# A change to a kernel

A Trainium2 kernel in raw Bass. Each change is traced through the code before it is run; then its result is given, and at the end why.

## The inputs

From the reference program:

~~~python
D_MODEL = 1024
BATCH = 1
SEQ = 512
DEPTH = 1
DEC_BATCH = 8
DEC_SEQ = 4
PAST_LEN = 256
PAGE_SIZE = 128
HEAD_DIM = 64
NSA_HEADS = D_MODEL // 128
NSA_KV_HEADS = 2
DSA_HEADS = D_MODEL // 128
DSA_KV_HEADS = 2
N_NSA_KV = 6
CMP_BLOCK = 32
CMP_STRIDE = 16
CMP_HIDDEN = 2 * HEAD_DIM
SEL_BLOCK = 64
N_SEL = 16
WINDOW = 512
IDX_HEADS = 4
IDX_DIM = 64
DSA_TOPK_MAX = 256
ROPE_THETA = 10000.0
Q_BLOCK = 128
EPS = 1e-6
NEG = -1e30
FORCED_SCORE = 1e4
IN_WIDTHS = (
    NSA_HEADS * HEAD_DIM,
    N_NSA_KV * NSA_KV_HEADS * HEAD_DIM,
    NSA_HEADS * 3,
    NSA_HEADS * HEAD_DIM,
    DSA_HEADS * HEAD_DIM,
    2 * DSA_KV_HEADS * HEAD_DIM,
    IDX_HEADS * IDX_DIM,
    IDX_DIM,
    IDX_HEADS,
    DSA_HEADS * HEAD_DIM,
    2 * D_MODEL,
)
IN_TOTAL = sum(IN_WIDTHS)
kernel_name = 'nsa_dsa_gated_hybrid_step'
_drawn_inputs = setup_inputs
def setup_inputs(seed: int = 0) -> dict:
    key = jax.random.key(seed)
    ks = jax.random.split(key, 20)
    f32 = jnp.float32
    n_pages = PAST_LEN // PAGE_SIZE
    n_used = DEC_BATCH * n_pages
    n_pool = n_used + (n_used + 3) // 4
    wb = min(WINDOW, PAST_LEN)
    width = NSA_HEADS * HEAD_DIM
    def nrm(k, shape, s=1.0):
        return jax.random.normal(k, shape, f32) * s
    page_table = jax.random.permutation(ks[0], n_pool)[:n_used].reshape(DEC_BATCH, n_pages).astype(jnp.int32)
    return {
        'x_prompt': nrm(ks[1], (BATCH, SEQ, D_MODEL)),
        'x_sample': nrm(ks[2], (DEC_BATCH, DEC_SEQ, D_MODEL)),
        'cache_nsa_kv': nrm(ks[3], (DEPTH, n_pool, PAGE_SIZE, 4, NSA_KV_HEADS, HEAD_DIM)),
        'cache_dsa_kv': nrm(ks[4], (DEPTH, n_pool, PAGE_SIZE, 2, DSA_KV_HEADS, HEAD_DIM)),
        'cache_dsa_idx_k': nrm(ks[5], (DEPTH, n_pool, PAGE_SIZE, IDX_DIM)),
        'state_nsa_win_kv': nrm(ks[6], (DEPTH, DEC_BATCH, wb, 2, NSA_KV_HEADS, HEAD_DIM)),
        'page_table': page_table,
        'c_prompt': nrm(ks[7], (BATCH, D_MODEL)),
        'c_sample': nrm(ks[8], (DEC_BATCH, D_MODEL)),
        'norm_g': 1.0 + nrm(ks[9], (DEPTH, D_MODEL), 0.02),
        'w_ada': nrm(ks[10], (DEPTH, D_MODEL, 3 * D_MODEL), 0.5 * D_MODEL ** -0.5),
        'b_ada': nrm(ks[11], (DEPTH, 3 * D_MODEL), 0.01),
        'w_in': nrm(ks[12], (DEPTH, D_MODEL, IN_TOTAL), D_MODEL ** -0.5),
        'cmp_pe': nrm(ks[13], (DEPTH, 2, CMP_BLOCK, HEAD_DIM), 0.1),
        'cmp_w1': nrm(ks[14], (DEPTH, 2, CMP_BLOCK * HEAD_DIM, CMP_HIDDEN), (CMP_BLOCK * HEAD_DIM) ** -0.5),
        'cmp_w2': nrm(ks[15], (DEPTH, 2, CMP_HIDDEN, HEAD_DIM), CMP_HIDDEN ** -0.5),
        'w_up_nsa': nrm(ks[16], (DEPTH, width, D_MODEL), width ** -0.5),
        'w_up_dsa': nrm(ks[17], (DEPTH, DSA_HEADS * HEAD_DIM, D_MODEL), (DSA_HEADS * HEAD_DIM) ** -0.5),
        'w_out': nrm(ks[18], (DEPTH, D_MODEL, D_MODEL), D_MODEL ** -0.5),
        'final_g': 1.0 + nrm(ks[19], (D_MODEL,), 0.02),
    }
def setup_inputs(seed=0):
    import zlib
    import numpy as np
    out = dict(_drawn_inputs(seed))
    spreads = {}
    factors = {'cache_nsa_kv': 4.409,
     'cache_dsa_kv': 2.688,
     'cache_dsa_idx_k': 3.016,
     'norm_g': 2.921,
     'b_ada': 4.218,
     'cmp_pe': 8.0,
     'cmp_w1': 3.86,
     'cmp_w2': 3.099,
     'final_g': 2.84}
    for name, (base, spread) in spreads.items():
        noise = np.random.default_rng([zlib.crc32(name.encode()), seed]).standard_normal(out[name].shape)
        drawn = base * np.exp(spread * noise) if base else spread * noise
        out[name] = jnp.asarray(drawn.astype(out[name].dtype))
    for name, factor in factors.items():
        out[name] = (out[name] * factor).astype(out[name].dtype)
    return out
~~~

## The kernel

This version passes the check below. Parts that the changes do not touch are left out, as marked.

~~~python
# ... lines 1 to 3 stand in the diff
F32 = mybir.dt.float32
F32R = mybir.dt.float32r
I32 = mybir.dt.int32
ALU = mybir.AluOpType
ACT = mybir.ActivationFunctionType
AX = mybir.AxisListType
P = 128
D = 1024
KT = D // P
SEQ = 512
NSEQ, NEW = 8, 4
NS = NSEQ * NEW
TOK = SEQ + NS
PAST = 256
PAGE = 128
NPAGE = PAST // PAGE
NT = 5
HD = 64
TOPK_P, TOPK_S = 128, (PAST + NEW) // 4
NCP, NCS = 31, 15
R_PROMPT, R_PE, R_SAMPLE = (0, 21 * 16), (4 * 16, 25 * 16), 5 * 16
R_BASE = (0, R_SAMPLE)
# ... lines 26 to 35 left out
NQ, NKV, DQ, DKV, IQ, NZ, DZ, MG = 0, 512, 1816, 2328, 2584, 1304, 2908, 3420
T_JOBS = [(IQ, 324), (NKV, 512), (NQ, 512), (DQ, 512), (NKV + 512, 280), (DKV, 256)]
# ... lines 38 to 43 stand in the diff
G_JOBS = [("z", 0), ("z", 1)] + [(k, c) for c in range(2) for k in ("mn", "un", "md", "ud")] + [("y", 0), ("y", 1)]
JOBS = [("T", i) for i in range(6)] + G_JOBS
G_EVAC = {"z": "a", "mn": "a", "md": "a", "un": "v", "ud": "v", "y": "v"}
PIECES = [2 if k in ("un", "ud") else 4 for k, _ in JOBS]
FIRST = [sum(PIECES[:i]) for i in range(len(JOBS) + 1)]
# ... lines 49 to 102 left out
UNITS = _plan_units()
# ... lines 104 to 115 left out
LAST_OF = {owner(u): i for i, u in enumerate(UNITS) if REAL[i]}
# ... lines 117 to 122 left out
def _plan_loads():
# ... lines 124 to 127 left out
    for job, extra in ((1, [("ada", 4, 0)]), (2, []),
                       (3, [("cmpw", 0, 0), ("ada", 4, 1)]),
                       (4, [("cmpw", 1, 0), ("ada", 5, 0)]), (5, [("ada", 5, 1)])):
# ... lines 131 to 133 left out
    LOADS.append(("w", 6, 1))
# ... lines 135 to 140 stand in the diff
CACHED_BEFORE = [("w", 1, 0), ("w", 3, 0), ("cmpw", 1, 0)]
# ... lines 142 to 156 left out
    at = 0
# ... lines 158 to 165 left out
def tables():
# ... lines 167 to 177 left out
    put("mcmp", mc.reshape(P, 128))
# ... lines 179 to 185 stand in the diff
    s4, g, j, tt = p // 32, p % 32 // 16, p % 16 // 4, p % 4
# ... lines 187 to 209 left out
def spread(ap, at, n):
    dims = [list(d) for d in ap.ap]
    return bass.AP(ap.tensor, ap.offset, dims[:at] + [[0, n]] + dims[at:])
def build(nc, a, o):
    ctx = ExitStack()
    with ctx:
        def sb(name, shape, dt=F32, st=ctx):
            return st.enter_context(nc.sbuf_tensor(name, shape, dt))
        def sem(name):
            return ctx.enter_context(nc.semaphore(name))
        tab = sb("tab", [P, NTAB])
        def tb(name, rows=P):
            return tab[0:rows, TAB[name][0]:TAB[name][1]]
        ident = tb("ident")
        hT = [sb(f"hT_{n}", [P, KT, TOK], F32R) for n in ("hi", "lo")]
        stage = [sb(f"stage{i}", [P, 2048]) for i in range(SLOTS)]
# ... lines 226 to 232 stand in the diff
        gT = sb("norm_gT", [P, KT])
        norm = sb("norm_stats", [P, 32])
        stats = sb("softmax_stats", [P, 4, 8])
        pages = sb("page_row", [1, NSEQ * NPAGE], I32)
# ... lines 237 to 243 stand in the diff
        knew = [None] + [sb(f"k_new_{n}", [P, NS], F32, abc) for n in ("slc", "win", "dsa")]
        kni = sb("k_new_idx", [HD, NS], F32, abc)
# ... lines 246 to 249 left out
        V = [None] + [sb(f"v_{n}", [P, NT, P], F32, abc) for n in ("slc", "win", "dsa")]
# ... lines 251 to 254 left out
        ab = ExitStack()
        stg = sb("staging", [P, 3, NT * 512], F32, ab)
        rope_b = sb("rope_b", [P, 2, 512], F32, ab)
# ... lines 258 to 261 left out
        relu_s = sb("relu_dots_sample", [P, NKS], F32, ab)
# ... lines 263 to 268 stand in the diff
        probT = sb("probT", [P, 2, 2, SEQ], F32, c_only)
# ... lines 270 to 280 left out
        sg2 = sb("sig_d", [P, 4, TOK], F32, d)
        mt = sb("merged", [P, 4, TOK], F32, d)
        yb = sb("y", [P, NT, D], F32, d)
        fgb = sb("final_g", [P, D], F32, d)
        gateP = sb("gate_prompt", [P, D], F32, d)
# ... lines 286 to 292 left out
        pe32 = aT[0:32, P:2 * P]
# ... lines 294 to 300 stand in the diff
        bank = [psum[:, i, :] for i in range(8)]
        in_tab, in_tab2, in_c, in_small, in_w2, in_cached = sem("in_tab"), sem("in_tab2"), sem("in_c"), sem("in_small"), sem("in_w2"), sem("in_cached")
# ... lines 303 to 311 left out
        small_made = sem("small_made")
        mod_done, mod_copied = sem("mod_done"), sem("mod_copied")
# ... lines 314 to 324 stand in the diff
        pt_done, pt_act, pt_dve = sem("pt_done"), sem("pt_act"), sem("pt_dve")
        pv_done, o_copied = sem("pv_done"), sem("o_copied")
        oS_laid, oS_turned = sem("oS_laid"), sem("oS_turned")
        g_done, g_act, g_dve = sem("g_done"), sem("g_act"), sem("g_dve")
        z_mul, oz_hi, oz_lo = sem("z_mul"), sem("oz_hi"), sem("oz_lo")
        m_made, mT_hi, mT_lo = sem("m_made"), sem("mT_hi"), sem("mT_lo")
        in_fg, in_xy = sem("in_fg"), sem("in_xy")
        gate_spread, gate_done, gate_made = sem("gate_spread"), sem("gate_done"), sem("gate_made")
        y_sum, y_sq, y_ms, y_root, y_out = sem("y_sum"), sem("y_sq"), sem("y_ms"), sem("y_root"), sem("y_out")
        def arrived(eng, key):
            i = LOAD_AT[key]
# ... lines 336 to 345 stand in the diff
            eng.wait_ge(aux_act if e == "a" else aux_dve, sum(x[3] == e for x in AUX[:i + 1]))
# ... lines 347 to 350 left out
        G0 = 6
        POOL_SPLITS = FIRST[G0]
        GA, GV = [0], [0]
        for kind, _ in G_JOBS:
# ... lines 355 to 357 left out
        def g_read(eng, g, t):
            if G_EVAC[G_JOBS[g][0]] == "a":
                eng.wait_ge(g_act, GA[g] + t + 1)
# ... lines 361 to 367 stand in the diff
                each = blocks_of(job)
                if t % each == each - 1:
# ... lines 370 to 379 stand in the diff
            return x.rearrange("p (h n) -> p h n", h=2)
# ... lines 381 to 385 left out
        def piece(n):
            job = max(j for j in range(len(JOBS)) if FIRST[j] <= n)
            q = n - FIRST[job]
            w = T_JOBS[JOBS[job][1]][1] if JOBS[job][0] == "T" else 512
            return ("w", job, q // 2), q % 2, w
# ... lines 391 to 401 left out
        def blocks_of(job):
            return 2 if JOBS[job][0] in ("un", "ud") else 1
# ... lines 404 to 410 stand in the diff
            return x.rearrange("p (j g d) -> p g j d", g=2, j=4)
# ... lines 412 to 458 left out
        def _(sp):
# ... lines 460 to 485 left out
            for i, key in enumerate(LOADS):
# ... lines 487 to 490 left out
                if former is not None:
# ... lines 492 to 497 stand in the diff
                st = ring[s]
# ... lines 499 to 547 left out
        def _(pool):
# ... lines 549 to 551 left out
            pool.memset(kzi[:, :, :], 0.0)
# ... lines 553 to 562 stand in the diff
                if n >= 2:
# ... lines 564 to 569 left out
            for job in range(6):
                if job == 1:
                    pool.dma_start(o["win_s"][0, :, 0:PAST - NEW].rearrange("s w x g d -> s (w x g d)"),
                                   a["state_nsa_win_kv"][0, :, NEW:PAST].rearrange("s w x g d -> s (w x g d)"))\
                        .then_inc(stored["old"], 16)
                for n in before_evac(job):
# ... lines 576 to 605 stand in the diff
                    continue
                kind, b, _, t = (*unit, 0)[:4]
# ... lines 608 to 610 left out
                if kind == "P":
                    n = NCP if b == CMP else P * (t + 1)
                    for g in range(2):
                        pool.tensor_scalar(prob[:, u % 4, g, 0:n], prob[:, u % 4, g, 0:n], s[:, 6 + g:7 + g], 1.0,
                                           ALU.mult, ALU.mult).then_inc(scaled, 1)
                else:
# ... lines 617 to 624 stand in the diff
            for name in ("idx", "kv", "dkv", "win"):
                pool.wait_ge(stored[name], 32)
            pool.wait_ge(stored["old"], 16)
        @block.tensor
        def _(pe):
            mm = pe.matmul
            def three(out, left, right, first, last, **kw):
                mm(out, left[0], right[0], start=first, stop=False, skip_group_check=True)
                mm(out, left[1], right[0], start=False, stop=False, skip_group_check=True)
                return mm(out, left[0], right[1], start=False, stop=last, skip_group_check=True)
# ... lines 635 to 679 left out
            for w in range(2):
                for k in range(KT):
                    last = mm(bank[7][:, 16 * (w * KT + k):16 * (w * KT + k) + 9],
                              mod[:, D * w + P * k:D * w + P * k + P], tb("gsel"), start=True, stop=True)
# ... lines 684 to 689 stand in the diff
                    q = n - FIRST[job]
                    _, _, w = piece(n)
                    if job == 0:
                        pe.wait_ge(h_lo, H_ORDER.index(2 * q + 1) + 1)
# ... lines 694 to 718 stand in the diff
                        pe.wait_ge(h_made, H_ORDER.index(KT) + 1)
# ... lines 720 to 724 left out
            def residual_gate(q):
                if q == 0:
# ... lines 727 to 729 left out
                    for k in range(KT):
                        mm(bank[5 + k // 4][:, P * (k % 4):P * (k % 4) + P], gate_p[:, k, :], ident, start=True, stop=True)
# ... lines 732 to 738 stand in the diff
                g = job - G0
# ... lines 740 to 766 left out
            def stg_tile(buf, t):
                return stg[0:rows(t), buf, 512 * t:512 * t + 512]
# ... lines 769 to 772 left out
            def aux(slot):
                for i, (at, kind, n, _) in enumerate(AUX):
# ... lines 775 to 789 left out
                    elif kind == "qi":
                        pe.wait_ge(roped, NT * (J_IDX + 1))
                        last = turn_tiles(out, lambda t: stg_tile(0, t)[:, P * n:P * n + P])
# ... lines 793 to 804 stand in the diff
                        pe.wait_ge(roped, NT * (job + 1))
# ... lines 806 to 809 left out
                    elif kind == "ikT":
                        pe.wait_ge(in_cached, 16 * 16)
                        for m in range(4):
# ... lines 813 to 819 stand in the diff
                            mm(out[:, 0:PAST], iqz[:, P * s:P * s + P], ikTs[:, s, :],
# ... lines 821 to 831 left out
                    elif kind in ("q", "qs"):
# ... lines 833 to 839 stand in the diff
                            return stg_tile(buf, t)[:, P * j:P * j + P]
# ... lines 841 to 848 stand in the diff
                        src = cached[:, :].rearrange("p (s r c) -> p s r c", s=NSEQ, r=2)
# ... lines 850 to 881 left out
                    elif kind == "cvs":
                        for x in range(8):
                            at = 16 * (8 * n + x)
                            last = mm(out[0:NCS, HD * x:HD * x + HD], aT[:, at:at + NCS], w2[:, 1, :],
                                      start=True, stop=True)
                    elif kind == "selx":
                        pe.wait_ge(sel_made, 1)
# ... lines 889 to 895 stand in the diff
            pe.wait_ge(in_tab2, 16)
            for job in range(G0):
                token_major(job, hT)
            def keys(b, t):
                return NCP if b == CMP else P * (t + 1)
            def bank_free(h):
                if h < 4:
                    pe.wait_ge(t_dve, NT * (G0 - 1) + h + 1)
                    return
                u = max(i for i in range(len(UNITS)) if AT[i] <= h - 4)
                if UNITS[u][0] in "KT":
                    pe.wait_ge(exped if h - 4 > AT[u] else masked, SIG[u] + 1)
                else:
                    pe.wait_ge(exped, SIG[u] + h - 4 - AT[u] + 1)
            def scores(u):
# ... lines 911 to 914 left out
                if kind in "PS" and b == DSA:
# ... lines 916 to 922 stand in the diff
                    bank_free(AT[u] + 1)
                    pe.transpose(out[1][:, 0:NS], stg_tile(STG[J_DKV], 4)[:, 0:P], ident[0:NS, 0:NS]).then_inc(s_done, 1)
                elif kind == "P":
                    j, t = unit[2:]
                    left = qT[PLAIN if b == CMP else ROT if b < DSA else DSAQ][:, j, P * t:P * t + P]
# ... lines 928 to 943 left out
                else:
                    T = unit[2]
# ... lines 946 to 1020 left out
            def turn_samples(u):
                for w, n in LAST_OF.items():
                    if n == u and OWNERS[w][0] in "ND":
                        T = OWNERS[w][1]
# ... lines 1025 to 1043 left out
        def _(act):
# ... lines 1045 to 1047 left out
            def tell(s):
                told[id(s)] = told.get(id(s), 0) + 1
                latest[:] = [s, told[id(s)]]
                return s, 1
# ... lines 1052 to 1054 left out
            def link(ins):
                ins.then_inc(*tell(act_step))
                own()
# ... lines 1058 to 1087 left out
            split_hi(1)
            for i, k in enumerate(H_ORDER):
# ... lines 1090 to 1095 stand in the diff
                if job == J_KV:
                    act.wait_ge(x_turned, KT + 1)
                if job == J_NQ:
                    act.wait_ge(ab_done, 1)
                if job == J_DKV:
# ... lines 1101 to 1113 stand in the diff
                        A(st[:, 384:512], ps[:, 384:512], ACT.Copy)
# ... lines 1115 to 1213 left out
            for job in range(G0, len(JOBS)):
# ... lines 1215 to 1246 left out
                if kind == "y":
                    for n in before_evac(job):
# ... lines 1249 to 1264 stand in the diff
        @block.vector
        def _(dve):
            told = {}
            latest = []
            def tell(s):
                told[id(s)] = told.get(id(s), 0) + 1
                latest[:] = [s, told[id(s)]]
                return s, 1
# ... lines 1273 to 1275 left out
            def link(ins):
                ins.then_inc(*tell(dve_step))
                own()
# ... lines 1279 to 1332 left out
            def read_tiles(job):
# ... lines 1334 to 1339 left out
                if job == J_DQ:
                    dve.wait_ge(stored["kv"], 32)
# ... lines 1342 to 1350 stand in the diff
                    own()
# ... lines 1352 to 1354 left out
                    ra = stg[0:r, STG[job], 512 * t + c0:512 * t + c0 + HD * H]
# ... lines 1356 to 1362 stand in the diff
                        x, ra, rb = (y.rearrange("p (h d) -> p h d", h=H) for y in (x, ra, rb))
                        cos, sin = (spread(y, 1, H) for y in (cos, sin))
# ... lines 1365 to 1367 left out
            def aux(slot):
                for i, (at, kind, n, e) in enumerate(AUX):
# ... lines 1370 to 1373 left out
                    if kind == "dots":
                        d = DOTS.index(n)
# ... lines 1376 to 1382 stand in the diff
                        stt(out=score[:, t - 1, 0:m], in0=relu_d[:, d % 2, 0:m], scalar=iw[:, t, h:h + 1], in1=acc,
                            op0=ALU.mult, op1=ALU.add).then_inc(*tell(score_added))
# ... lines 1385 to 1394 stand in the diff
                        continue
# ... lines 1396 to 1414 left out
                    elif kind == "grow":
                        link(tt(gtmp[:, :], src[:, 0:24], tb("headmask"), ALU.mult))
# ... lines 1417 to 1432 stand in the diff
                link(dve.max(top8[0:n, :], row))
# ... lines 1434 to 1451 left out
            for job in range(G0):
# ... lines 1453 to 1457 left out
                    rounds(2, 4)
# ... lines 1459 to 1465 stand in the diff
            def mask_max(u):
# ... lines 1467 to 1491 left out
                else:
                    T = UNITS[u][2]
# ... lines 1494 to 1584 left out
            for job in range(G0, len(JOBS)):
# ... lines 1586 to 1591 left out
                for t in range(4 if kind != "y" else 0):
# ... lines 1593 to 1603 left out
                    elif kind in ("un", "ud"):
# ... lines 1605 to 1612 left out
                        if kind == "ud":
# ... lines 1614 to 1619 stand in the diff
                if kind == "y":
                    for n in before_evac(job):
                        split_lo(n)
                        if job == len(JOBS) - 2 and n == FIRST[job] + 2:
# ... lines 1624 to 1661 stand in the diff
                    for n in after_evac(job):
# ... lines 1663 to 1680 left out
    for name, shape in OUTPUTS:
# ... lines 1682 to 1685 left out
~~~

## The check

Each version is built for the chip and then run in the instruction-level simulator with its race detector on. The run must end, and the outputs must be finite and agree with the reference within bounds. A version can fail by a data race, a semaphore race, a deadlock, NaN or inf, wrong values, a read of memory that it has not written, or a refusal by the build. The simulator fills memory that was never written with NaN and refuses most reads of bytes that still belong to an earlier tile.

## Change 1, to the kernel above

~~~diff
--- before.py
+++ after.py
@@ -1,3 +1,4 @@
+import math
 from contextlib import ExitStack
 import concourse.bass as bass
 from concourse import mybir
@@ -38,6 +39,7 @@
 J_IDX, J_KV, J_NQ, J_DQ, J_WIN, J_DKV = range(6)
 ROPED = [(0, 5), (256, 2), (0, 8), (0, 8), (0, 2), (0, 2)]
 STG = [0, 1, 0, 1, 2, 0]
+BY_QUARTERS = (J_IDX, J_NQ, J_DQ)
 ACT_READS = [1, 1, 1, 0, 1, 1]
 CMP, SLC, WIN, DSA = range(4)
 PLAIN, ROT, DSAQ = range(3)
@@ -135,6 +137,9 @@
     for job in range(7, len(JOBS)):
         weights(job)
 _plan_loads()
+TILES = (4, 0, 1, 2, 3)
+SAMPLED = [i for i, x in enumerate(JOBS) if x[0] in "Ty"]
+SAMPLES_AT = {0: (2, 2), SAMPLED[-2]: (1, 3)}
 SLOTS = 2
 FIRST_SLOTS, N_FIRST = 4, 8
 H_ORDER = [0, 1, KT, *range(2, KT)]
@@ -179,7 +184,7 @@
     inv = np.float32(10000.0) ** (-np.arange(32, dtype=np.float32) / np.float32(32))
     pos = np.zeros((NT, P), np.float32)
     pos[:4] = np.arange(SEQ).reshape(4, P)
-    pos[4, :NS] = PAST + np.arange(NS) % NEW
+    pos[4] = PAST + p % NEW
     ang = (pos[:, :, None] * inv).astype(np.float32).transpose(1, 0, 2).astype(np.float64)
     put("cos", np.concatenate([np.cos(ang), np.cos(ang)], 2).reshape(P, 320))
     put("sin", np.concatenate([-np.sin(ang), np.sin(ang)], 2).reshape(P, 320))
@@ -226,7 +231,9 @@
         whl = [[sb(f"w_{n}{i}", [P, 2, 512], F32R) for i in range(2)] for n in ("hi", "lo")]
         cT = sb("cT", [P, KT, 32])
         gateT = sb("gateT", [P, KT, 9])
-        bada = sb("b_ada", [6, 512])
+        mS = sb("b_ada_merged_samples", [P, KT, 2 * NS])
+        bada = mS[0:6, :, :].rearrange("p k n -> p (k n)")
+        mS = mS[:, :, 0:NS]
         gates = sb("gates", [P, NT, 24])
         grow = sb("gate_rows", [P, 2, 3])
         gtmp = sb("gate_tmp", [P, 24])
@@ -237,7 +244,7 @@
         top8 = sb("top8", [P, 8])
         abc = ExitStack()
         qT = [sb(f"qT_{n}", [P, 4, SEQ], F32, abc) for n in ("plain", "rot", "dsa")]
-        qTi = sb("qT_idx", [P, 2, TOK], F32, abc)
+        qTi = sb("qT_idx", [P, 2, SEQ], F32, abc)
         cached = sb("cached", [P, 2048], F32, abc)
         kT = [None, sb("kT_slc", [P, SEQ], F32, abc), cached[:, 0:SEQ], cached[:, SEQ:2 * SEQ]]
         kzi = sb("kz_idx", [P, 2, SEQ], F32, abc)
@@ -263,6 +270,7 @@
         iw = sb("idx_w", [P, NT, 4], F32, ab)
         iwr = sb("idx_w_rows", [P, 1], F32, ab)
         AB = sb("mod_AB", [P, 2, KT, 9], F32, ab)
+        hS = sb("h_samples", [P, KT, NS], F32, ab)
         ab.close()
         c_only = ExitStack()
         oT = sb("oT", [P, 8, TOK], F32, c_only)
@@ -294,7 +302,7 @@
         ikTs = rTs[0:HD]
         iqz = qT[DSAQ][0:HD, 0:2, :].rearrange("p j n -> p (j n)")
         iqa = qT[DSAQ][0:HD, 2, 0:P]
-        gateS = sg2[:, :, :].rearrange("p a n -> p (a n)")[0:NS, 0:D]
+        gateS = sg2[:, :, :].rearrange("p a n -> p (a n)")[:, 0:2 * P]
         gate_p = zs[:, :, :].rearrange("p a n -> p (a n)")[:, 0:D].rearrange("p (k n) -> p k n", k=KT)
         mod_part = relu_d[:, 0, :]
         psum = ctx.enter_context(nc.psum_tensor("psum", [P, 8, 512], F32))
@@ -314,11 +322,11 @@
         ab_done, ab_made = sem("ab_done"), sem("ab_made")
         squared, ms_made, rooted, xn_made = sem("squared"), sem("ms_made"), sem("rooted"), sem("xn_made")
         x_turned, h_made, h_hi, h_lo = sem("x_turned"), sem("h_made"), sem("h_hi"), sem("h_lo")
-        t_done, t_dve, t_act = sem("t_done"), sem("t_dve"), sem("t_act")
+        t_done, t_dve, t_act, q_done = sem("t_done"), sem("t_dve"), sem("t_act"), sem("q_done")
         roped = sem("roped")
         aux_done, aux_act, aux_dve = sem("aux_done"), sem("aux_act"), sem("aux_dve")
         score_added = sem("score_added")
-        iq_laid, sdots_weighted, sel_made = sem("iq_laid"), sem("sdots_weighted"), sem("sel_made")
+        sdots_weighted, sel_made = sem("sdots_weighted"), sem("sel_made")
         stored = {n: sem(f"stored_{n}") for n in ("idx", "kv", "dkv", "win", "old", "y")}
         s_done, masked, exped = sem("scores_done"), sem("masked"), sem("exped")
         r_made, scaled = sem("r_made"), sem("scaled")
@@ -336,10 +344,24 @@
             eng.wait_ge(loaded[slot(i)], 16 * sum(dmas_of(LOADS[k]) for k in range(i + 1) if slot(k) == slot(i)))
         def staged(key):
             return ring[slot(LOAD_AT[key])]
+        def stg_quarters(buf):
+            return stg[:, buf, 4 * 512:4 * 512 + P]
+        def sample_parts(job, w):
+            if JOBS[job][0] == "y" or job == J_KV:
+                return [(q, 0, w[:, P * q:P * q + P]) for q in range(4)]
+            if job == J_IDX:
+                return [(h, 0, w[:, HD * h:HD * h + HD]) for h in range(4)] + [(h, HD, w[:, 256:324]) for h in range(4)]
+            if job in (J_NQ, J_DQ):
+                pairs = w.rearrange("p (g j d) -> p j g d", g=2, j=4)
+                return [(j, 0, pairs[:, j]) for j in range(4)]
+            parts = [(0, 0, w[:, 0:P]), (1, 0, w[:, P:2 * P])]
+            return parts + ([(2, 0, w[:, 256:280])] if job == J_WIN else [])
         def rows(t):
             return NS if t == 4 else P
         def act_tiles(job, t):
-            return 5 * sum(ACT_READS[:job]) + (t + 1 if ACT_READS[job] else 0)
+            return 5 * sum(ACT_READS[:job]) + (place(t) + 1 if ACT_READS[job] else 0)
+        def place(t):
+            return TILES.index(t)
         def aux_wait(eng, kind, n):
             i = AUX_AT[(kind, n)]
             e = AUX[i][3]
@@ -361,7 +383,7 @@
             else:
                 eng.wait_ge(g_dve, GV[g] + t + 1)
         def g_signals(g):
-            return sum({"y": 4, "un": 2, "ud": 2}.get(k, 0) for k, _ in G_JOBS[:g])
+            return sum({"y": 3, "un": 2, "ud": 2}.get(k, 0) for k, _ in G_JOBS[:g])
         def tile_ready(eng, job, t):
             g = job - G0
             if g >= 0 and G_JOBS[g][0] != "y":
@@ -370,10 +392,12 @@
                     eng.wait_ge(piece_used, FIRST[job] + t // each + 1)
                 else:
                     eng.wait_ge(g_done, g_signals(g) + t // 2 + 1)
-            elif t == NT - 1:
+            elif t == 4:
+                eng.wait_ge(q_done, 2 * SAMPLED.index(job) + 2)
+            elif t == 3:
                 eng.wait_ge(piece_used, FIRST[job + 1])
             elif g < 0:
-                eng.wait_ge(t_done, (NT - 1) * job + t + 1)
+                eng.wait_ge(t_done, 3 * job + t + 1)
             else:
                 eng.wait_ge(g_done, g_signals(g) + t + 1)
         def halves(x):
@@ -404,7 +428,7 @@
         def h_part(x, k):
             return x[:, k, 0:SEQ] if k < KT else x[:, :, SEQ:TOK]
         def h_flat(i, k):
-            return rope_b[:, i % 2, :] if k < KT else rope_b[:, i % 2, 0:KT * NS].rearrange("p (k n) -> p k n", k=KT)
+            return rope_b[:, i % 2, :] if k < KT else hS[:, :, :]
         def by_group(x):
             return x.rearrange("p (g j d) -> p g j d", g=2, j=4)
         def by_pair(x):
@@ -492,6 +516,8 @@
                     old = LOADS[former]
                     if old[0] == "w":
                         sp.wait_ge(lo_made, FIRST[old[1]] + 2 * old[2] + 2)
+                        if old[1] in SAMPLED:
+                            sp.wait_ge(q_done, 2 * SAMPLED.index(old[1]) + old[2] + 1)
                     else:
                         sp.wait_ge(pe_freed, PE_LOADS.index(former) + 1)
                 s = slot(i)
@@ -553,10 +579,10 @@
             for q in qS:
                 pool.memset(q[:, :], 0.0)
             pool.memset(iqz, 0.0).then_inc(zeroed, 1)
-            def stores(name, buf, n, prompt, sample):
+            def stores(name, buf, n, m, prompt, sample):
                 pool.dma_start(prompt, stg[:, buf, :].rearrange("p (t n) -> p t n", t=NT)[:, 0:4, n[0]:n[1]])\
                     .then_inc(stored[name], 16)
-                pool.dma_start(sample, stg[0:NS, buf, 4 * 512 + n[0]:4 * 512 + n[1]]).then_inc(stored[name], 16)
+                pool.dma_start(sample, stg[0:NS, buf, 4 * 512 + m[0]:4 * 512 + m[1]]).then_inc(stored[name], 16)
             def split_lo(n):
                 pool.wait_ge(hi_made, n + 1)
                 arrived(pool, piece(n)[0])
@@ -576,30 +602,33 @@
                     if n < POOL_SPLITS:
                         split_lo(n)
                 c0, H = ROPED[job]
-                for t in range(NT):
+                for t in TILES:
                     r = rows(t)
-                    n = NT * job + t
+                    n = NT * job + place(t)
                     dst = stg[0:r, STG[job], 512 * t + c0:512 * t + c0 + HD * H]
+                    rb = rope_b[0:r, n % 2, 0:HD * H]
+                    if t == 4 and job in BY_QUARTERS:
+                        dst, rb = stg_quarters(STG[job]), rope_b[:, n % 2, 0:P]
                     pool.wait_ge(t_dve, n + 1)
-                    pool.tensor_tensor(dst, dst, rope_b[0:r, n % 2, 0:HD * H], ALU.add).then_inc(roped, 1)
+                    pool.tensor_tensor(dst, dst, rb, ALU.add).then_inc(roped, 1)
                 for m in after_evac(job):
                     if m < POOL_SPLITS:
                         split_lo(m)
                 pool.wait_ge(roped, NT * (job + 1))
                 if job == J_IDX:
-                    stores("idx", 0, (256, 320), o["idx_p"][0, 0].rearrange("(t p) c -> p t c", p=P),
+                    stores("idx", 0, (256, 320), (HD, P), o["idx_p"][0, 0].rearrange("(t p) c -> p t c", p=P),
                            o["idx_s"][0].rearrange("s t c -> (s t) c"))
                 elif job == J_KV:
-                    pool.wait_ge(t_act, act_tiles(J_KV, 4))
-                    stores("kv", 1, (0, 512), o["nsa_p"][0, 0].rearrange("(t p) x g d -> p t (x g d)", p=P),
+                    pool.wait_ge(t_act, act_tiles(J_KV, 3))
+                    stores("kv", 1, (0, 512), (0, 512), o["nsa_p"][0, 0].rearrange("(t p) x g d -> p t (x g d)", p=P),
                            o["nsa_s"][0].rearrange("s t x g d -> (s t) (x g d)"))
                 elif job == J_DKV:
-                    pool.wait_ge(t_act, act_tiles(J_DKV, 4))
-                    stores("dkv", 0, (0, 256), o["dsa_p"][0, 0].rearrange("(t p) x g d -> p t (x g d)", p=P),
+                    pool.wait_ge(t_act, act_tiles(J_DKV, 3))
+                    stores("dkv", 0, (0, 256), (0, 256), o["dsa_p"][0, 0].rearrange("(t p) x g d -> p t (x g d)", p=P),
                            o["dsa_s"][0].rearrange("s t x g d -> (s t) (x g d)"))
                 elif job == J_WIN:
-                    pool.wait_ge(t_act, act_tiles(J_WIN, 4))
-                    stores("win", 2, (0, 256), o["win_p"][0, 0].rearrange("(t p) x g d -> p t (x g d)", p=P),
+                    pool.wait_ge(t_act, act_tiles(J_WIN, 3))
+                    stores("win", 2, (0, 256), (0, 256), o["win_p"][0, 0].rearrange("(t p) x g d -> p t (x g d)", p=P),
                            o["win_s"][0, :, PAST - NEW:PAST].rearrange("s t x g d -> s t (x g d)"))
             for u, unit in enumerate(UNITS):
                 if not REAL[u]:
@@ -617,8 +646,8 @@
                     n = NCS if b == CMP else NKS
                     pool.tensor_scalar(prob[:, u % 4, 0, 0:n], prob[:, u % 4, 0, 0:n], s[:, 6:7], 1.0, ALU.mult,
                                        ALU.mult).then_inc(scaled, 1)
-            for t in range(NT):
-                pool.wait_ge(y_out, t + 1)
+            for t in TILES:
+                pool.wait_ge(y_out, place(t) + 1)
                 dst = o["y_s"].rearrange("s t n -> (s t) n") if t == 4 else o["y_p"][0, P * t:P * t + P]
                 pool.dma_start(dst, yb[0:rows(t), t, :]).then_inc(stored["y"], 16)
             pool.wait_ge(stored["y"], 16 * NT)
@@ -684,6 +713,32 @@
             last.then_inc(ab_done, 1)
             turn_x(5)
             turn_x(6)
+            def samples(job, e):
+                left = hS
+                if JOBS[job] == ("y", 0):
+                    left = mS
+                    pe.wait_ge(mT_lo, 4 * e + 4)
+                    if not e:
+                        g_read(pe, job - G0 - 1, 2)
+                        g_read(pe, job - G0 - 2, 2)
+                elif JOBS[job] == ("y", 1):
+                    left = mS
+                    if not e:
+                        g_read(pe, job - G0 - 1, place(4))
+                elif job and not e:
+                    pe.wait_ge(t_dve, NT * (job - 1) + place(4) + 1)
+                elif not job and not e:
+                    pe.wait_ge(h_made, H_ORDER.index(4) + 1)
+                _, _, w = piece(FIRST[job])
+                arrived(pe, ("w", job, e))
+                for k in range(4 * e, 4 * e + 4):
+                    right = staged(("w", job, e))[:, w * (k % 4):w * (k % 4) + w]
+                    for q, at, cols in sample_parts(job, right):
+                        n = math.prod(cols.shape[1:])
+                        out = bank[4][NS * q:NS * q + NS, at:at + n]
+                        last = mm(out if len(cols.shape) == 2 else out.rearrange("p (g d) -> p g d", g=2),
+                                  left[:, k, :], cols, start=(k == 0), stop=(k == KT - 1), skip_group_check=True)
+                last.then_inc(q_done, 1)
             def token_major(job, left):
                 for n in range(FIRST[job], FIRST[job + 1]):
                     pe.wait_ge(lo_made, n + 1)
@@ -694,25 +749,25 @@
                     if JOBS[job] == ("y", 0):
                         pe.wait_ge(mT_lo, 2 * q + 2)
                     final = n == FIRST[job + 1] - 1
-                    for t in range(NT):
-                        r = rows(t)
+                    for e in range(2):
+                        if q == SAMPLES_AT.get(job, (0, 2))[e]:
+                            samples(job, e)
+                    for t in range(4):
                         if q == 0 and 0 < job < G0:
-                            pe.wait_ge(t_dve, NT * (job - 1) + t + 1)
+                            pe.wait_ge(t_dve, NT * (job - 1) + place(t) + 1)
                         if q == 0 and job == 0:
                             pe.wait_ge(h_made, H_ORDER.index(t) + 1)
-                            if t == 4:
-                                pe.wait_ge(h_lo, H_ORDER.index(KT) + 1)
                         if q == 0 and JOBS[job] == ("y", 0):
                             g_read(pe, job - G0 - 1, t // 2)
                             g_read(pe, job - G0 - 2, t // 2)
                         if q == 0 and JOBS[job] == ("y", 1):
-                            g_read(pe, job - G0 - 1, t)
+                            g_read(pe, job - G0 - 1, place(t))
                         for i in range(2):
                             k = 2 * q + i
-                            last = three(bank[t][0:r, 0:w], [x[:, k, P * t:P * t + r] for x in left],
+                            last = three(bank[t][:, 0:w], [x[:, k, P * t:P * t + P] for x in left],
                                          [w_part(x, n, w)[:, i * w:i * w + w] for x in range(2)],
                                          q == 0 and i == 0, final and i == 1)
-                        if final and t < NT - 1:
+                        if final and t < 3:
                             last.then_inc(t_done if job < G0 else g_done, 1)
                     last.then_inc(piece_used, 1)
                     if q == 0 and job == 0:
@@ -732,7 +787,8 @@
                 else:
                     pe.wait_ge(gate_made, 1)
                 for k in range(4):
-                    last = mm(bank[7][0:NS, P * k:P * k + P], cT[:, 4 * q + k, :], ident, start=True, stop=True)
+                    last = mm(bank[7][NS * k:NS * k + NS, P * q:P * q + P], cT[:, 4 * q + k, :], ident, start=True,
+                              stop=True)
                 last.then_inc(gate_done, 1)
             def feature_major(job):
                 kind, c = JOBS[job]
@@ -793,12 +849,10 @@
                     elif kind == "ki":
                         last = turn_tiles(out, lambda t: stg_tile(0, t)[:, 256:320], HD)
                     elif kind == "si":
-                        src = stg_tile(0, 4)
-                        pe.transpose(out[:, 0:NS], src[:, 0:P], ident[0:NS, 0:NS])
-                        pe.transpose(out[:, NS:2 * NS], src[:, P:2 * P], ident[0:NS, 0:NS])
-                        last = pe.transpose(out[0:HD, 2 * NS:3 * NS], src[:, 256:320], ident[0:NS, 0:NS])
+                        pe.transpose(out[0:HD, 0:P], stg_quarters(0)[:, 0:HD], ident)
+                        last = pe.transpose(out[0:HD, P:P + NS], stg_quarters(0)[0:NS, HD:P], ident[0:NS, 0:NS])
                     elif kind == "cmpT":
-                        pe.wait_ge(t_act, act_tiles(J_KV, 4))
+                        pe.wait_ge(t_act, act_tiles(J_KV, 3))
                         last = turn_tiles(out, lambda t: stg_tile(1, t)[:, P * n:P * n + P])
                     elif kind in ("k", "kn"):
                         job, c0 = {SLC: (J_KV, 256), DSA: (J_DKV, 0), WIN: (J_WIN, 0)}[n]
@@ -813,7 +867,7 @@
                             at = HD * (4 * n + m)
                             last = pe.transpose(out[0:HD, P * m:P * m + P], cached[:, at:at + HD], ident)
                     elif kind == "sdots":
-                        pe.wait_ge(iq_laid, 1)
+                        aux_wait(pe, "si", 0)
                         for m in range(4):
                             aux_wait(pe, "ikT", m)
                         for s in range(NSEQ):
@@ -833,7 +887,7 @@
                         which, j = n if kind == "q" else (n, 0)
                         job, buf = {PLAIN: (J_NQ, 2), ROT: (J_NQ, 0), DSAQ: (J_DQ, 1)}[which]
                         if which == PLAIN:
-                            pe.wait_ge(t_act, act_tiles(J_NQ, 4))
+                            pe.wait_ge(t_act, act_tiles(J_NQ, 3))
                         else:
                             pe.wait_ge(roped, NT * (job + 1))
                         def pair(t, j):
@@ -841,8 +895,7 @@
                         if kind == "q":
                             last = turn_tiles(out, lambda t: pair(t, j))
                         else:
-                            for j in range(4):
-                                last = pe.transpose(out[:, NS * j:NS * j + NS], pair(4, j), ident[0:NS, 0:NS])
+                            last = pe.transpose(out[:, 0:P], stg_quarters(buf), ident)
                     elif kind == "raw":
                         s, m = n
                         pe.wait_ge(in_cached, 16 * 16 * (s + 2))
@@ -889,7 +942,7 @@
                         last = mm(out[:, 0:NKS], tb("expand", NS)[:, P * n:P * n + P], scoreS[:, :], start=True,
                                   stop=True)
                     elif kind == "grow":
-                        pe.wait_ge(t_act, act_tiles(J_WIN, 4))
+                        pe.wait_ge(t_act, act_tiles(J_WIN, 3))
                         last = mm(out[:, 0:24], tb("expand", NS)[:, P * n:P * n + P], gates[0:NS, 4, :], start=True,
                                   stop=True)
                     last.then_inc(aux_done, 1)
@@ -916,7 +969,7 @@
                     n = UNITS.index(("T", DSA))
                     pe.wait_ge(exped, SIG[n + 1])
                     pe.wait_ge(masked, SIG[n + 1])
-                    pe.wait_ge(t_act, act_tiles(J_DKV, 4))
+                    pe.wait_ge(t_act, act_tiles(J_DKV, 3))
                 if kind == "T":
                     pe.wait_ge(roped, NT * (J_DKV + 1))
                     turn_tiles(out[0], lambda t: stg_tile(STG[J_DKV], t)[:, 0:P]).then_inc(s_done, 1)
@@ -1090,6 +1143,23 @@
                 act.wait_ge(h_made, i + 1)
                 own()
                 A(h_part(hT[0], k), h_flat(i, k), ACT.Copy).then_inc(*tell(h_hi))
+            def read_samples(job, st):
+                quarter = [bank[4][NS * q:NS * q + NS, 0:P] for q in range(4)]
+                if job == J_IDX:
+                    for h in range(4):
+                        last = A(iwr[NS * h:NS * h + NS, :], bank[4][NS * h:NS * h + NS, P + h:P + h + 1], ACT.Copy)
+                elif job == J_KV:
+                    for q in (0, 1, 3):
+                        A(st[:, P * q:P * q + P], quarter[q], ACT.Copy)
+                    last = A(V[SLC][0:NS, 4, :], quarter[3], ACT.Copy)
+                elif job == J_NQ:
+                    last = A(stg_quarters(2), bank[4][:, 0:P], ACT.Copy)
+                else:
+                    A(st[:, P:2 * P], quarter[1], ACT.Copy)
+                    last = A(V[DSA if job == J_DKV else WIN][0:NS, 4, :], quarter[1], ACT.Copy)
+                    if job == J_WIN:
+                        last = A(gates[0:NS, 4, :], quarter[2][:, 0:24], ACT.Sigmoid)
+                return last
             def read_tiles(job):
                 if not ACT_READS[job]:
                     return
@@ -1101,13 +1171,15 @@
                     act.wait_ge(aux_done, aux_last_read(J_NQ))
                 if job == J_WIN:
                     act.wait_ge(aux_done, aux_last_read(J_NQ))
-                for t in range(NT):
+                for t in TILES:
                     r = rows(t)
                     tile_ready(act, job, t)
                     own()
                     ps = bank[t][0:r, :]
                     st = stg[0:r, STG[job], 512 * t:512 * t + 512]
-                    if job == J_IDX:
+                    if t == 4:
+                        last = read_samples(job, st)
+                    elif job == J_IDX:
                         last = A(iw[0:r, t, :], ps[:, 320:324], ACT.Copy)
                     elif job == J_KV:
                         A(st[:, 0:256], ps[:, 0:256], ACT.Copy)
@@ -1249,16 +1321,17 @@
                         split_hi(n)
                     for i in range(NT + c):
                         if i < NT:
-                            r = rows(i)
+                            t = TILES[i]
+                            r = rows(t)
                             act.wait_ge(y_sum, NT * c + i + 1)
                             own()
-                            A(mt[0:r, 0, 0:512], yb[0:r, i, 512 * c:512 * c + 512], ACT.Square,
-                              accum_out=norm[0:r, 2 * i + c:2 * i + c + 1]).then_inc(*tell(y_sq))
+                            A(mt[0:r, 0, 0:512], yb[0:r, t, 512 * c:512 * c + 512], ACT.Square,
+                              accum_out=norm[0:r, 2 * t + c:2 * t + c + 1]).then_inc(*tell(y_sq))
                         if c and i:
-                            t = i - 1
+                            t = TILES[i - 1]
                             r = rows(t)
                             own()
-                            act.wait_ge(y_ms, t + 1)
+                            act.wait_ge(y_ms, i)
                             A(norm[0:r, 18 + t:19 + t], norm[0:r, 12 + t:13 + t], ACT.Sqrt).then_inc(*tell(y_root))
                     for n in after_evac(job):
                         split_hi(n)
@@ -1342,9 +1415,9 @@
                     dve.wait_ge(aux_done, aux_last_read(J_KV))
                 if job in (J_DKV, J_WIN):
                     dve.wait_ge(aux_done, aux_last_read(J_NQ))
-                for t in range(NT):
+                for t in TILES:
                     r = rows(t)
-                    n = NT * job + t
+                    n = NT * job + place(t)
                     tile_ready(dve, job, t)
                     if ACT_READS[job]:
                         dve.wait_ge(t_act, act_tiles(job, t))
@@ -1356,7 +1429,14 @@
                     rb = rope_b[0:r, n % 2, 0:HD * H]
                     cos = tb("cos", r)[:, HD * t:HD * t + HD]
                     sin = tb("sin", r)[:, HD * t:HD * t + HD]
-                    if H == 8:
+                    if t == 4 and (job in BY_QUARTERS or job == J_KV):
+                        at = slice(0, P) if job in BY_QUARTERS else slice(2 * NS, 3 * NS)
+                        x = bank[4][at, 0:P].rearrange("p (h d) -> p h d", h=2)
+                        if job in BY_QUARTERS:
+                            ra, rb = stg_quarters(STG[job]), rope_b[:, n % 2, 0:P]
+                        ra, rb = (y.rearrange("p (h d) -> p h d", h=2) for y in (ra, rb))
+                        cos, sin = (spread(tb(y)[at, HD * t:HD * t + HD], 1, 2) for y in ("cos", "sin"))
+                    elif H == 8:
                         x, ra, rb = by_group(x), by_pair(ra), by_pair(rb)
                         cos, sin = (spread(spread(y, 1, 4), 1, 2) for y in (cos, sin))
                     else:
@@ -1376,7 +1456,7 @@
                         t, h = n
                         m = P * (t + 1)
                         aux_wait(dve, "dots", n)
-                        dve.wait_ge(t_act, act_tiles(J_IDX, 4))
+                        dve.wait_ge(t_act, act_tiles(J_IDX, 3))
                         if d:
                             dve.wait_ge(score_added, d)
                         acc = tb("mrow")[:, SEQ - m:SEQ] if h == 0 else score[:, t - 1, 0:m]
@@ -1385,10 +1465,7 @@
                         continue
                     if kind == "sdots":
                         aux_wait(dve, "sdots", 0)
-                        dve.wait_ge(t_act, act_tiles(J_IDX, 4))
-                        for h in range(4):
-                            x = cp(iwr[NS * h:NS * h + NS, :], iw[0:NS, 4, h:h + 1])
-                        link(x)
+                        dve.wait_ge(t_act, act_tiles(J_IDX, 3))
                         ts(relu_s[:, :], relu_s[:, :], iwr[:, 0:1], None, ALU.mult).then_inc(*tell(sdots_weighted))
                         continue
                     if e != "v":
@@ -1417,16 +1494,11 @@
                         dve.tensor_reduce(grow[:, n, :], gtmp[:, :].rearrange("p (h b) -> p b h", b=3), AX.X, ALU.add)\
                             .then_inc(*tell(aux_dve))
                     elif kind == "si":
-                        cp(qTi[:, :, SEQ:TOK], src[:, 0:2 * NS].rearrange("p (j n) -> p j n", j=2))
-                        cp(kni[:, :], src[0:HD, 2 * NS:3 * NS]).then_inc(*tell(aux_dve))
-                        aux_wait(dve, "si", 0)
                         dve.wait_ge(zeroed, 2)
-                        for h in range(4):
-                            x = qTi[64 * (h % 2):64 * (h % 2) + 64, h // 2, SEQ:TOK]
-                            dst = bass.AP(iqz.tensor, iqz.offset + NS * h, [iqz.ap[0], [P + NEW, NSEQ], [1, NEW]])
-                            cp(dst, x.rearrange("p (s t) -> p s t", s=NSEQ))
-                            y = cp(iqa[:, NS * h:NS * h + NS], x)
-                        y.then_inc(*tell(iq_laid))
+                        cp(kni[:, :], src[0:HD, P:P + NS])
+                        cp(iqa, src[0:HD, 0:P])
+                        dst = bass.AP(iqz.tensor, iqz.offset, [iqz.ap[0], [NS, 4], [P + NEW, NSEQ], [1, NEW]])
+                        cp(dst, src[0:HD, 0:P].rearrange("p (h s t) -> p h s t", h=4, s=NSEQ)).then_inc(*tell(aux_dve))
                     else:
                         moves(kind, n, src, lambda o, x: cp(o, x)).then_inc(*tell(aux_dve))
             def take_top(row, n):
@@ -1459,7 +1531,7 @@
                 elif job > 3:
                     rounds(3, 4)
                 read_tiles(job)
-            dve.wait_ge(t_act, act_tiles(J_WIN, 4))
+            dve.wait_ge(t_act, act_tiles(J_WIN, 3))
             gv = gates[:, 0, :].rearrange("p (h b) -> p h b", b=3)[:, :, 0]
             link(ts(gv, gv, tb("vis"), None, ALU.mult))
             dve.wait_ge(aux_act, sum(x[3] == "a" for x in AUX))
@@ -1614,6 +1686,7 @@
                             own()
                             tt(mt[:, t, :], mt[:, t, :], gate[:, t, :], ALU.add).then_inc(*tell(m_made))
                             own()
+                            cp(mS[:, 4 * c + t, :], mt[:, t, SEQ:TOK])
                             dve.wait_ge(mT_hi, 4 * c + t + 1)
                             tt(mT[1][:, 4 * c + t, :], mt[:, t, :], mT[0][:, 4 * c + t, :].bitcast(F32),
                                ALU.subtract).then_inc(*tell(mT_lo))
@@ -1624,38 +1697,44 @@
                             dve.wait_ge(gate_done, 1)
                             cp(gateP[:, 0:512], bank[5][:, :])
                             cp(gateP[:, 512:1024], bank[6][:, :])
-                            cp(gateS[:, 0:512], bank[7][0:NS, :]).then_inc(*tell(gate_made))
+                            cp(gateS[:, 0:P], bank[7][:, 0:P]).then_inc(*tell(gate_made))
                             dve.wait_ge(gate_done, 2)
-                            link(cp(gateS[:, 512:1024], bank[7][0:NS, :]))
+                            link(cp(gateS[:, P:2 * P], bank[7][:, P:2 * P]))
                     if c == 0:
                         dve.wait_ge(in_xy, 16 * NT)
                     for i in range(NT + 2 * c):
                         if i < NT:
-                            r = rows(i)
-                            tile_ready(dve, job, i)
+                            t = TILES[i]
+                            r = rows(t)
+                            tile_ready(dve, job, t)
                             own()
-                            gate = (gateS if i == 4 else gateP)[0:r, 512 * c:512 * c + 512]
                             tmp = sg[0:r, i % 4, 0:512]
-                            tt(tmp, bank[i][0:r, :], gate, ALU.mult).then_inc(*tell(g_dve))
+                            if t < 4:
+                                x = tt(tmp, bank[t][:, :], gateP[:, 512 * c:512 * c + 512], ALU.mult)
+                            else:
+                                for q in range(4):
+                                    x = tt(tmp[:, P * q:P * q + P], bank[4][NS * q:NS * q + NS, 0:P],
+                                           gateS[NS * q:NS * q + NS, P * c:P * c + P], ALU.mult)
+                            x.then_inc(*tell(g_dve))
                             dve.wait_ge(g_dve, GV[g] + i + 1)
-                            y = yb[0:r, i, 512 * c:512 * c + 512]
+                            y = yb[0:r, t, 512 * c:512 * c + 512]
                             tt(y, y, tmp, ALU.add).then_inc(*tell(y_sum))
                         if c and 0 <= i - 1 < NT:
-                            t = i - 1
+                            t = TILES[i - 1]
                             r = rows(t)
                             own()
-                            dve.wait_ge(y_sq, NT + t + 1)
+                            dve.wait_ge(y_sq, NT + i)
                             link(tt(norm[0:r, 12 + t:13 + t], norm[0:r, 2 * t:2 * t + 1],
                                     norm[0:r, 2 * t + 1:2 * t + 2], ALU.add))
                             ts(norm[0:r, 12 + t:13 + t], norm[0:r, 12 + t:13 + t], 1.0 / D, EPS, ALU.mult, ALU.add)\
                                 .then_inc(*tell(y_ms))
                         if c and i >= 2:
-                            t = i - 2
+                            t = TILES[i - 2]
                             r = rows(t)
                             own()
-                            dve.wait_ge(y_root, t + 1)
+                            dve.wait_ge(y_root, i - 1)
                             link(dve.reciprocal(norm[0:r, 24 + t:25 + t], norm[0:r, 18 + t:19 + t]))
-                            if t == 0:
+                            if i == 2:
                                 dve.wait_ge(in_fg, 16)
                             stt(out=yb[0:r, t, :], in0=yb[0:r, t, :], scalar=norm[0:r, 24 + t:25 + t],
                                 in1=fgb[0:r, :], op0=ALU.mult, op1=ALU.mult).then_inc(*tell(y_out))
~~~

### Trace

1. Hunks in order.
   - Constants: `BY_QUARTERS`, `TILES = (4, 0, 1, 2, 3)`, `SAMPLED`, `SAMPLES_AT`; the position table fills all of row 4.
   - Buffers: `mS` over `bada`; `qTi` narrows to SEQ; new `hS`; `gateS` becomes [128, 256].
   - Semaphores: `q_done` is added, `iq_laid` goes.
   - Helpers: `stg_quarters`, `sample_parts`, `act_tiles`, `place`, `tile_ready`; `g_signals` counts 3 per y job.
   - SP: a further `q_done` wait before a stage slot is reused.
   - Pool: rope add, stores and y stores follow `TILES`.
   - PE: `samples` writes bank 4 in four 32-partition quarters; `token_major` keeps tiles 0 to 3; bank 7 gets the gate in quarters; `si` and `qs` transposes change.
   - ACT: `read_samples` reads bank 4; the y norms follow `TILES`.
   - DVE: rope of tile 4, `si` layout, `mS` copy, gate and y sums by quarters.

2. Semaphore `q_done`. Each sampled job calls `samples` for e = 0 and 1, so job index i ends at 2i+2, the value in `tile_ready`. Job 0 has both halves at q = 2; ("y", 0) has them at q = 1 and 3; the rest at 0 and 2. Half 1 of a job loads pieces 2 and 3, and in no case does e = 1 fall after q = 3. The SP wait for half h is 2*index+h+1, raised by the `samples` call that reads that half. No call waits for a load behind the slot it holds. Closed.

3. Counts `t_done` and `g_done`. Tiles 0, 1, 2 signal (`if final and t < 3`), so 3 per job; tile 3 is covered by `piece_used`. `3 * job + t + 1` and `"y": 3` agree. The first evacuated tile is 4, with place 0; the last is 3, with place 4, so `act_tiles(J_KV, 3)` still gives the full count. Closed.

4. Bank 4 between jobs. For job 1 at e = 0, PE waits `t_dve >= NT*(job-1)+place(4)+1` = 1, raised after DVE reads tile 4 of job 0. DVE itself waits `t_act` first where ACT reads. For y, `g_read(..., place(4))` covers y0 to y1. On job 0, `H_ORDER.index(4) + 1` = 6 exceeds the count 3 at which KT's `hS` is made. Closed on the printed lines.

5. Operands of `samples`. `left[:, k, :]` is [128, 32] F32 and `staged(...)` is F32. Outputs start at 0, 32, 64, 96, which the Trainium skill's TensorE page lists as column tiles. For J_NQ, `pairs[:, j]` is [128, 2, 64] and `math.prod` gives 128 columns. Legal.

6. Accumulation on job 0. `sample_parts(J_IDX, w)` returns (h, 0, 64 columns) for h = 0..3, then (h, HD, `w[:, 256:324]`, 68 columns) for the same h = 0..3. All go to `bank[4][NS*q : NS*q+NS, at:at+n]`, so each quadrant holds two groups, columns 0..63 and 64..131. Both use `start=(k == 0)`. Are two starts in one bank and quadrant harmless when their columns are disjoint?

7. By hand for quadrant 0.
   - k = 0, part (0, 0): start, columns 0..63 hold product 0, bits set.
   - k = 0, part (0, 64): start. The Trainium skill's PSUM page says that a starting matmul clears the bits of the whole 2 KiB bank over the quadrants it writes, not just its own columns. Bits 0..63 become clear, data stays; 64..131 are written and set.
   - k = 1, part (0, 0): no start; bits 0..63 are clear, so it overwrites. Product 0 is lost. The bits are set again.
   - k = 1, part (0, 64): bits set, adds.
   - k = 2 to 7: both add.
   Columns 0..63 end with k = 1..7 only; 64..131 are complete. The same holds in quadrants 1, 2 and 3, since all four (h, HD) parts come after the (h, 0) parts. `skip_group_check=True` does not alter the bits.

8. Do other sampled jobs share the fault? J_KV and y use one part per quadrant q = 0..3; J_NQ and J_DQ likewise; J_DKV uses 0, 1; J_WIN uses 0, 1, 2. One group per quadrant, and the page says groups in different quadrants are independent. Only J_IDX has two groups.

9. Where do the bad columns go? DVE takes `x = bank[4][at, 0:P]` with two heads of 64: columns 0..63 are indexer query head h for the 32 sample tokens, and 64..127 the new key. They are roped into `stg_quarters(0)`, transposed in `si`, and `cp(iqa, src[0:HD, 0:P])` and the `iqz` copy feed the sample scores. The key goes right to `kni` and `idx_s`, and the weights to `iwr`. So sample queries lack 128 of 1024 input features, about a third of their norm, finite. The top 65 of 260 keys for every sample then differs, and DSA attention over different keys changes `y_s`.

10. Layout of `si`: `iqz` offset NS*h + (P+NEW)*s + t places head h, sequence s, token t in block s. The old loop gave the same address. `zeroed` is awaited before. The removed `iq_laid` wait is replaced by `aux_wait(pe, "si", 0)`, whose increment comes last on DVE. Closed.

11. Rope of tile 4 for J_KV reads bank 4 partitions 64..95, table rows 64..95, and writes rows 0..31. `pos[4] = PAST + p % NEW` gives those rows the same angles since 64 is a multiple of 4. The definition of `p` is left out. Quarter 3 (V) is copied by ACT as `quarter[3]` to `V[SLC]`, and quarters 0, 1, 3 to staging; quarter 2 comes from rope. Complete.

12. Gate and y. `bank[7][NS*k.., P*q..]` holds feature 128*(4q+k); y job c reads `gateS[NS*q.., P*c..]` for feature 512c+128q. Matches. PE's second gate write waits `gate_made`. `mS` is copied from `mt` before the `mT_lo` increment on the same DVE queue, and PE waits `mT_lo >= 4e+4`. The old `bada` bytes were last used by the modulation matmuls, before the first `mS` copy. y norms: at i, `y_sq >= NT + i` is tile index i-1 of the second half. Agrees.

13. Weighing. No race, deadlock or refusal shows in the printed lines; the riskiest ordering, bank 4 reuse, closes with `t_dve`. The certain finding is the lost k = 0 product in J_IDX's sample queries, on every schedule and without any NaN. It should surface as wrong sample outputs through a changed key selection. The doubt left is how far the check's bounds tolerate that shift.

Verdict before the run: it gives wrong values (chance of passing: 14 in 100).

### Result

The version failed with a data race.

~~~text
PsumBankConflict: PSUM bank conflict (core 0): PE WRITE(psum) and the earlier Activation READ(psum) both use PSUM bank 1, partitions 0-31, and nothing orders them: the earlier instruction is Activation instruction #160 and engine PE is only synchronized with Activation instructions through #158.
Prior Instruction I-7083 : ACT Activation out=[dt.float32@v_dsa_set+128:[[640, 128], [1, 128]]] in=[dt.float32@psum_set+640:[[4096, 128], [1, 128]], 0, 1, 0] func=ActivationFunctionType.Copy  update:S[t_act]++1
Current Instruction I-3245 :  PE Matmult out=[dt.float32@psum_set+512:[[4096, 128], [1, 31]]] in=[dt.float32@ckT_set+2048:[[32, 64], [1, 31]], dt.float32@qT_plain_set+131456:[[2048, 64], [1, 128]]] start_tensor_calc=True stop_tensor_calc=True tile_size=(64, 128) tile_position=(64, 0)  update:S[scores_done]++1
~~~

## Trying a fix

PE writes compressed-block scores, `ckT` against `qT_plain`, into bank 1, and nothing orders that write after Activation #160's read of it. That read fills `v_dsa` from column 128, so it is tile 1 of `J_DKV`; PE is synchronized only through #158. The caller is likely `bank_free(1)`, which waits `t_dve >= 25+1+1 = 27`. Before the change, 27 meant tile 1. `for t in TILES:` now starts with tile 4, so counts 26 to 30 stand for tiles 4, 0, 1, 2, 3, and 27 proves only tile 0. All four banks are one short; `place(h)` gives 27, 28, 29 and 30. DVE waits `t_act` per tile, so `t_dve` covers Activation too. Separately, step 7's second start in `samples` is mended: only the part at column 0 starts, and the other finds cleared bits.

~~~diff
--- before.py
+++ after.py
@@ -738,5 +738,6 @@
                         out = bank[4][NS * q:NS * q + NS, at:at + n]
                         last = mm(out if len(cols.shape) == 2 else out.rearrange("p (g d) -> p g d", g=2),
-                                  left[:, k, :], cols, start=(k == 0), stop=(k == KT - 1), skip_group_check=True)
+                                  left[:, k, :], cols, start=(k == 0 and at == 0), stop=(k == KT - 1),
+                                  skip_group_check=True)
                 last.then_inc(q_done, 1)
             def token_major(job, left):
@@ -954,5 +955,5 @@
             def bank_free(h):
                 if h < 4:
-                    pe.wait_ge(t_dve, NT * (G0 - 1) + h + 1)
+                    pe.wait_ge(t_dve, NT * (G0 - 1) + place(h) + 1)
                     return
                 u = max(i for i in range(len(UNITS)) if AT[i] <= h - 4)
~~~

Bank 1 now waits for 28, raised after tile 1; the last bank waits for 30, which DVE reaches before any unit, so no deadlock is added. In `J_IDX` each quadrant's start at column 0 clears the bank's bits, so the part at `HD` overwrites first and then adds, and keeps product 0 of both parts. The remaining risk is another order that rested on tile 4 being last, in left-out lines, or a value fault this race hid. Chance of passing: 76 in 100.

The patched version passed the check.

The pass confirms that `place(h)` orders bank 1's score write after tile 1's read. The simulator alone ran this; the patched version was not run on a chip. The patch cures the race and keeps the sample tiles first. The call of `bank_free(1)` before this score write stands in left-out lines, so the call itself is inferred; the changed wait is the only line of the patch that bears on the race. The `at == 0` hunk was never run alone, so its need is argued, not proven.

## Why change 1 failed

The deciding rule is in the message and in the Trainium skill's PSUM page: TensorE writing and ScalarE reading one bank and quadrant at once collide. The fault is real on a chip: error 1004 and mostly wrong data in the read, if the two overlap in time. Before the change the loop was `range(NT)`, so `h + 1` was the right position for each of the four tiles. A count says how many tiles have been read; which ones follows only from the order in which they are read.

The trace in hindsight. Step 3 checked `act_tiles`, `t_done` and `g_done` under the new order and closed. Step 4 took only bank 4 among the `t_dve` waits, and step 13 rested on "bank 4 reuse, closes with `t_dve`". No step visited `bank_free`, whose printed line the change leaves untouched while its neighbours in `token_major` gain `place(t)`. Putting each h below 4 in that line and comparing with `TILES` would have shown the gap.

Steps 6 and 7 found a separate fault: two `start=(k == 0)` groups in one quadrant. By the PSUM page it is real, but the failing run stopped before any value was compared, and the later run mended both at once, so its effect alone was never seen. The patched version does not have it. Step 13's "No race" is false.

To carry over. When a change permutes the order in which tiles raise a counting semaphore, list every wait on that semaphore, the unedited ones above all, and check that its count still covers the tile it is meant for. A wait for the full count needs no change; a wait for one tile needs that tile's new position.
